# A change to a kernel

A Trainium2 kernel in Tile. Each change is traced through the code before it is run; then its result is given, and at the end why.

## The inputs

From the reference program:

~~~python
D_MODEL = 1024
BATCH = 1
SEQ = 512
DEPTH = 2
GRID_W = 64
CTX_LEN = 256
EPS = 1e-6
NEG_INF = -1e30
ROPE_THETA = 10000.0
Q_BLOCK = 128
DA_HEADS = 4
DA_HEAD_DIM = 64
DA_QK_WIDTH = DA_HEADS * 2 * DA_HEAD_DIM
DA_V_WIDTH = DA_HEADS * 2 * DA_HEAD_DIM
ROPE_AXIS = DA_HEAD_DIM // 2
ROPE_HALF = ROPE_AXIS // 2
SG_CHUNK = 128
SG_GROUPS = 4
SG_WIDTH = 512
SG_GROUP_DIM = SG_WIDTH // SG_GROUPS
NA_HEADS = 8
NA_HEAD_DIM = 64
NA_WIDTH = NA_HEADS * NA_HEAD_DIM
NA_ROWS_MAX = 8
NA_COLS = 16
N_BRANCH = 3
BRANCH_WIDTH = 512
OFF_KA = 0
OFF_VA = OFF_KA + DA_QK_WIDTH
OFF_KC = OFF_VA + DA_V_WIDTH
OFF_VC = OFF_KC + NA_WIDTH
KV_COLS = OFF_VC + NA_WIDTH
OFF_QA = KV_COLS
OFF_QC = OFF_QA + DA_QK_WIDTH
OFF_ZB = OFF_QC + NA_WIDTH
OFF_GATE = OFF_ZB + 2 * SG_WIDTH
IN_COLS = OFF_GATE + N_BRANCH * D_MODEL
N_GROUPS = 4
EXPERTS_PER_GROUP = 8
N_EXPERTS = N_GROUPS * EXPERTS_PER_GROUP
TOP_K = 2
D_EXPERT = 512
MOE_BLOCK = 128
~~~

The reference program's inputs, by name, type and shape:

~~~text
x: float32 [1, 512, 1024]
c: float32 [1, 1024]
ctx: float32 [1, 256, 1024]
c_ctx: float32 [1024]
w_ada: float32 [2, 1024, 6144]
b_ada: float32 [2, 6144]
g_norm_mix: float32 [2, 1024]
g_norm_ffn: float32 [2, 1024]
w_in: float32 [2, 1024, 7168]
da_lambda: float32 [2, 4, 64]
da_subln_g: float32 [2, 128]
sg_ln_g: float32 [2, 512]
sg_ln_b: float32 [2, 512]
sg_w: float32 [2, 4, 128, 128]
sg_b: float32 [2, 4, 128]
na_rpb: float32 [2, 8, 15, 31]
w_branch: float32 [2, 3, 512, 1024]
w_out: float32 [2, 1024, 1024]
moe_w_group: float32 [2, 1024, 4]
moe_b_group: float32 [2, 4]
moe_w_router: float32 [2, 1024, 32]
moe_b_router: float32 [2, 32]
moe_w_gate: float32 [2, 32, 1024, 512]
moe_w_up: float32 [2, 32, 1024, 512]
moe_w_down: float32 [2, 32, 512, 1024]
g_final: float32 [1024]
~~~

## The kernel

This version passes the check below. Parts that the changes do not touch are left out, as marked.

~~~python
import math
from contextlib import ExitStack
import numpy as np
import concourse.bass as bass
import concourse.tile as tile
from concourse import mybir
from concourse.bass import ds
from concourse._compat import with_exitstack
F32 = mybir.dt.float32
F32R = mybir.dt.float32r
BF = mybir.dt.bfloat16
I32 = mybir.dt.int32
AF = mybir.ActivationFunctionType
ALU = mybir.AluOpType
AX = mybir.AxisListType
PSUM = bass.MemoryType.PSUM
DRAM = bass.MemoryType.DRAM
D = 1024
KC = 8
TL = 512
TC = 256
T0 = TL + TC
EPS = 1e-6
NEG = -1e30
NE = 32
NOV = (12, 8)
OOB = 1.0e6
SWAP = [i ^ 16 for i in range(32)]
# ... lines 29 to 31 left out
def backbone(ctx: ExitStack, tc: tile.TileContext, a, out, dbg=None):
    nc = tc.nc
    dbg = dbg or {}
    V, S, G, PE, SP = nc.vector, nc.scalar, nc.gpsimd, nc.tensor, nc.sync
    const = ctx.enter_context(tc.tile_pool(name="const", bufs=1))
    big = ctx.enter_context(tc.tile_pool(name="big", bufs=2))
    dram = ctx.enter_context(tc.tile_pool(name="dram", bufs=1, space=DRAM))
    ctx.enter_context(tc.manual_schedule())
    jp = const.tile([128, 128], F32, name="jp")
    G.iota(jp, pattern=[[1, 128]], base=0, channel_multiplier=-1, allow_small_or_imprecise_dtypes=True)
    ident = const.tile([128, 128], F32, name="ident")
    V.tensor_scalar(ident, jp, 0.0, None, op0=ALU.is_equal)
    tri = const.tile([128, 128], BF, name="tri")
    V.tensor_scalar(tri, jp, 0.0, None, op0=ALU.is_gt)
    ones = const.tile([128, 128], F32, name="ones")
    V.memset(ones, 1.0)
    onesb = const.tile([128, 128], BF, name="onesb")
    V.memset(onesb, 1.0)
    epst = const.tile([128, 1], F32, name="epst")
    V.memset(epst, EPS)
    mhalf = const.tile([128, 1], F32, name="mhalf")
    V.memset(mhalf, -0.5)
    pidx = const.tile([128, 1], F32, name="pidx")
    G.iota(pidx, pattern=[[0, 1]], base=0, channel_multiplier=1, allow_small_or_imprecise_dtypes=True)
    io128 = const.tile([128, 128], F32, name="io128")
    G.iota(io128, pattern=[[1, 128]], base=0, channel_multiplier=0, allow_small_or_imprecise_dtypes=True)
    cvec = const.tile([128, KC, 2], F32, name="cvec")
    SP.dma_start(cvec, a["cond"])
    S.activation(cvec, cvec, AF.Silu)
    vecs = const.tile([128, 5, KC], F32, name="vecs")
    SP.dma_start(vecs, a["gvec"])
    bada = const.tile([128, 2, 48], F32, name="bada")
    SP.dma_start(bada, a["b_ada"])
    gsub = const.tile([128, 2], F32, name="gsub")
    SP.dma_start(gsub, a["gsub"])
    lamv = big.tile([128, 2, 4, 64], F32, tag="big", name="lamv")
    SP.dma_start(lamv, a["lam"].rearrange("(o l) f d -> o l f d", o=1).to_broadcast([128, 2, 4, 64]))
    rbias = const.tile([128, 2, 36], F32, name="rbias")
    SP.dma_start(rbias, a["rbias"].rearrange("(o l) e -> o l e", o=1).to_broadcast([128, 2, 36]))
    modT = [const.tile([128, 2, 48], F32, name=f"mod{l}") for l in range(2)]
    nlam = const.tile([128, 2], F32, name="nlam")
    gpost = const.tile([128, 2], F32, name="gpost")
    lt = big.tile([128, 2, 2, 64], F32, tag="big", name="lt")
    ls = const.tile([128, 2, 2], F32, name="ls")
# ... lines 76 to 85 left out
    hnext = dram.tile([128, KC, T0], F32, name="hnext")
    yd = [[dram.tile([128, 4, T0], F32, name=f"yd{l}{i}") for i in range(3)] for l in range(2)]
    sgd = [dram.tile([TL, 512], F32, name=f"sgd{l}") for l in range(2)]
    xs = [dram.tile([(T0, TL)[l], D], F32, name=f"xs{l}") for l in range(2)]
    yb = [dram.tile([2 * (T0, TL)[l], D], F32, name=f"yb{l}") for l in range(2)]
    def split(hi, lo, x):
        S.copy(hi, x)
        V.tensor_sub(lo, x, hi.bitcast(F32))
    def mm3(ps, parts):
        n = len(parts)
        for i, (lh, ll, rh, rl) in enumerate(parts):
            PE.matmul(ps, lh, rh, start=(i == 0), stop=False)
            PE.matmul(ps, lh, rl, start=False, stop=False)
            PE.matmul(ps, ll, rh, start=False, stop=(i == n - 1))
    def mixer(l, hsrc):
        last = l == 1
        TT = TL if last else T0
        NT = TT // 128
        st = ExitStack()
        wp = st.enter_context(tc.tile_pool(name=f"w{l}", bufs=3))
        p1s = ExitStack()
        p1 = p1s.enter_context(tc.tile_pool(name=f"p1{l}", bufs=1))
        pps = ExitStack()
        pp = pps.enter_context(tc.tile_pool(name=f"pp{l}", bufs=1, space=PSUM))
        mod = modT[l]
        mA = p1.tile([128, 2, KC], F32, name="mA")
# ... lines 112 to 126 left out
        raw, ready, at = {}, {}, {"n": 0}
        def wload(i):
            if i < len(seq) and i not in raw:
                k = seq[i]
                src = {"ada": lambda: a["w_ada"][k[1], k[2]], "in": lambda: a["w_in"][l, k[1]],
                       "out": lambda: a["w_out"][l, k[1]]}[k[0]]()
                t = wp.tile([128, KC, 256], F32, tag="wr", name="wr", bufs=2)
                SP.dma_start(t, src)
                raw[i] = t
        def wsplit(i):
            if i < len(seq) and i not in ready:
                t = raw[i]
                if seq[i][0] == "ada":
                    ready[i] = t
                else:
                    h = wp.tile([128, KC, 256], F32R, tag="wh", name="wh", bufs=2)
                    lo = wp.tile([128, KC, 256], F32R, tag="wl", name="wl", bufs=2)
                    split(h, lo, t)
                    ready[i] = (h, lo)
        def unit(*want):
            i = at["n"]
            assert seq[i] == want, (seq[i], want)
            at["n"] += 1
            for j in range(2):
                wload(i + j)
            wsplit(i)
            return ready[i]
        def ahead():
            i = at["n"]
            wsplit(i)
            if i < len(seq) and seq[i][0] != "ada":
                wload(i + 1)
        def ada(al, n, pool, tagp, tagt):
            w = unit("ada", al, n)
            ps = pool.tile([128, 512], F32, tag=tagp, name="adaps", bufs=3)
            for k in range(KC):
                PE.matmul(ps[:2, :256], cvec[:, k, :], w[:, k, :], start=(k == 0), stop=(k == KC - 1))
            row = wp.tile([2, 256], F32, tag="row", name="row", bufs=2)
            S.copy(row, ps[:2, :256])
            pt = pool.tile([128, 512], F32, tag=tagt, name="adat", bufs=1)
            for j in range(2):
                PE.transpose(pt[:, 2 * j:2 * j + 2], row[:, j * 128:(j + 1) * 128], ident[:2, :2])
            for j in range(2):
                ch = 2 * n + j
                V.tensor_scalar_add(modT[al][:, :, ch], pt[:, 2 * j:2 * j + 2], bada[:, al, ch:ch + 1])
        if l == 0:
            for n in range(8):
                ada(0, n, pp, "pj", "tr")
# ... lines 175 to 178 left out
        for i in range(2):
            t = p1.tile([128, 4, T0], F32, tag="v", name="ht", bufs=2)
            (SP, S)[i].dma_start(t, hsrc[:, 4 * i:4 * i + 4, :])
            ht.append(t)
        psl = pp.tile([128, 512], F32, tag="pj", name="nl", bufs=3)
        psc = pp.tile([128, 512], F32, tag="pj", name="nx", bufs=3)
        for k in range(KC):
            sq = p1.tile([128, T0], F32, tag="sc", name="sq", bufs=4)
# ... lines 187 to 189 left out
        rstd = p1.tile([128, T0], F32, tag="sc", name="rstd", bufs=4)
# ... lines 191 to 193 left out
        xh = big.tile([128, KC, T0], F32R, tag="big", name="xh")
        xl = big.tile([128, KC, T0], F32R, tag="big", name="xl")
        for k in range(KC):
            t = p1.tile([128, T0], F32, tag="sc", name="xn", bufs=4)
# ... lines 198 to 202 left out
        cos = p1.tile([128, TL], F32, name="cos")
        SP.dma_start(cos, a["cos"])
        sin = p1.tile([128, TL], F32, name="sin")
        SP.dma_start(sin, a["sin"])
        Q = [p1.tile([128, 2, 2, T0], F32R, name=f"Q{i}") for i in range(2)]
# ... lines 208 to 210 left out
        def proj_w(w, sub, lo, n, tag="pj"):
            ps = pp.tile([128, 512], F32, tag=tag, name="pj", bufs=3)
            wh, wl = w
            c = slice(sub * 128, sub * 128 + 128)
            mm3(ps[:, :n], [(wh[:, k, c], wl[:, k, c], xh[:, k, lo:lo + n], xl[:, k, lo:lo + n]) for k in range(KC)])
            return ps
        def proj_x(w, nt):
            ps = pp.tile([128, 512], F32, tag="pj", name="pjx", bufs=3)
            wh, wl = w
            c = slice(nt * 128, nt * 128 + 128)
            mm3(ps[:, :256], [(xh[:, k, c], xl[:, k, c], wh[:, k, :], wl[:, k, :]) for k in range(KC)])
            return ps
        vv = p1.tile([128, 6, 512], F32, tag="v", name="vv", bufs=2)
# ... lines 224 to 230 left out
        sgw = p1.tile([128, 2, 4, 128], F32, tag="E", name="sgw", bufs=2)
        S.dma_start(sgw, a["sgw"][l])
        sgb = p1.tile([128, 2, 512], F32, tag="E", name="sgb", bufs=2)
        S.dma_start(sgb, a["sgb"][l].rearrange("(o v) n -> o v n", o=1).to_broadcast([128, 2, 512]))
        lng = p1.tile([128, 512], F32, tag="wT", name="lng", bufs=2)
        S.dma_start(lng, a["sgln"][l, 0:1].to_broadcast([128, 512]))
        lnb = p1.tile([128, 512], F32, tag="wT", name="lnb", bufs=2)
        S.dma_start(lnb, a["sgln"][l, 1:2].to_broadcast([128, 512]))
        for nt in range(NT):
            bs = p1.tile([128, 6], F32, tag="sm", name="bs", bufs=8)
            V.bn_stats(bs, vv[:, nt, :])
            mv = p1.tile([128, 4], F32, tag="sm", name="mv", bufs=8)
# ... lines 243 to 253 left out
        uT = p1.tile([128, 4, T0], F32, tag="v", name="uT", bufs=2)
# ... lines 255 to 264 left out
        for n in range(NT):
            var = 0 if n < 4 else 1
            ps = pp.tile([128, 512], F32, tag="pj", name="sgp", bufs=3)
# ... lines 268 to 270 left out
            t = p1.tile([128, 512], F32, tag="sc", name="sgt", bufs=4)
# ... lines 272 to 281 left out
        def proj_v(u, nm):
            if u in (4, 10):
                vs_[nm] = p1.tile([128, 6, 512], F32, tag="v", name=nm, bufs=2)
            v = vs_[nm]
            w = unit("in", u)
            for nt in range(6):
                if nt == 2:
                    ahead()
                ps = proj_x(w, nt)
                S.copy(v[:, nt, (u % 2) * 256:(u % 2 + 1) * 256], ps[:, :256])
                yield
        def rope(ps):
            sh = p1.tile([128, TL], F32, tag="sc", name="sh", bufs=4)
            V.stream_shuffle(sh, ps, SWAP)
            t = p1.tile([128, TL], F32, tag="sc", name="rt", bufs=4)
            V.tensor_mul(t, ps, cos)
            V.tensor_mul(sh, sh, sin)
            V.tensor_add(t, t, sh)
            return t
        def putq(q, m, dst, src_rows, x):
            S.copy(q[src_rows, m, 0, dst], x)
            V.tensor_sub(q[src_rows, m, 1, dst], x, q[src_rows, m, 0, dst].bitcast(F32))
        def pair(u, i, da, res):
            w = unit("in", u)
            K = p1.tile([128, 2, T0], F32R, tag="K", name="K", bufs=2)
# ... lines 307 to 338 left out
        S_pool = {}
        def da_units(h):
            box = {}
            def make(qb):
                lat = qb < 4
                nk = T0 if lat else TC
                k0 = 0 if lat else TL
                nkt = nk // 128
                c = slice(qb * 128, qb * 128 + 128)
                t = {}
                def A():
                    K, q = kqs[h]
                    if qb == 0:
                        box["y"] = p1.tile([128, T0], F32, tag="ych", name="ych", bufs=1)
                    s = S_pool["p"].tile([128, 2, T0], F32, tag="S", name="S", bufs=1)
                    for m in range(2):
                        b = (512, 256)[m] if lat else TC
                        for (o, n) in ((0, b), (b, nk - b)):
                            if n:
                                mm3(s[:, m, o:o + n], [(q[:, m, 0, c], q[:, m, 1, c], K[:, 0, k0 + o:k0 + o + n],
                                                        K[:, 1, k0 + o:k0 + o + n])])
                    sm = t["sm"] = p1.tile([128, 8], F32, tag="sm", name="sm", bufs=8)
                    V.tensor_reduce(sm[:, 0:2], s[:, :, :nk], axis=AX.X, op=ALU.max)
                    V.tensor_scalar_mul(sm[:, 0:2], sm[:, 0:2], -0.125)
                    e = t["e"] = p1.tile([128, 2, T0], F32, tag="E", name="E", bufs=2)
                    for m in range(2):
                        S.activation(e[:, m, :nk], s[:, m, :nk], AF.Exp, bias=sm[:, m:m + 1], scale=0.125,
                                     accum_out=sm[:, 2 + m:3 + m])
                def B():
                    sm, e = t["sm"], t["e"]
                    V.reciprocal(sm[:, 4:6], sm[:, 2:4])
                    V.tensor_mul(sm[:, 5:6], sm[:, 5:6], nlam[:, l:l + 1])
                    V.tensor_scalar_mul(e[:, 1, :nk], e[:, 1, :nk], sm[:, 5:6])
                    V.scalar_tensor_tensor(e[:, 0, :nk], e[:, 0, :nk], sm[:, 4:5], e[:, 1, :nk],
                                           op0=ALU.mult, op1=ALU.add)
                def C():
                    sm, e = t["sm"], t["e"]
                    wT = p1.tile([128, 6, 128], F32, tag="wT", name="wT", bufs=2)
                    for g in range(0, nkt, 3):
                        n = min(3, nkt - g)
                        tr = pp.tile([128, 512], F32, tag="tr", name="tr", bufs=1)
                        for i in range(n):
                            PE.transpose(tr[:, i * 128:(i + 1) * 128], e[:, 0, (g + i) * 128:(g + i + 1) * 128], ident)
                        dst = wT[:, g:g + n, :].rearrange("p a b -> p (a b)")
                        if g:
                            V.tensor_copy(dst, tr[:, :n * 128])
                        else:
                            S.copy(dst, tr[:, :n * 128])
                    o = pp.tile([128, 512], F32, tag="o", name="o", bufs=1)
                    for i in range(nkt):
                        PE.matmul(o[:, :128], wT[:, i, :], vs_["va"][:, k0 // 128 + i, h * 128:(h + 1) * 128],
                                  start=(i == 0), stop=(i == nkt - 1))
                    yo = t["yo"] = p1.tile([128, 128], F32, tag="yo", name="yo", bufs=2)
                    S.activation(yo, o[:, :128], AF.Square, accum_out=sm[:, 6:7])
                    V.tensor_scalar(sm[:, 6:7], sm[:, 6:7], 1.0 / 128, EPS, op0=ALU.mult, op1=ALU.add)
                    G.tensor_tensor(sm[:, 7:8], sm[:, 6:7], mhalf, op=ALU.pow)
                    V.tensor_scalar_mul(yo, o[:, :128], sm[:, 7:8])
                def Dd():
                    tr = pp.tile([128, 512], F32, tag="tr", name="trq", bufs=1)
                    PE.transpose(tr[:, :128], t["yo"], ident)
                    S.activation(box["y"][:, c], tr[:, :128], AF.Copy, scale=gpost[:, l:l + 1])
                    if qb == NT - 1:
                        G.dma_start(yd[l][0][:, h, :TT], box["y"][:, :TT])
                return A, B, C, Dd
            return [make(qb) for qb in range(NT)]
        VT = ((0, 1), (1, 2), (2, 3), (0, 3))
        def na_units(hp):
            box = {}
            def make(m, j):
                h = 2 * hp + m
                r = slice(m * 64, m * 64 + 64)
                vs = slice(h * 64, h * 64 + 64)
                lat = j < 4
                t = {}
                if lat:
                    segs = (((0, 0, 256), (256, 512, 256)), ((0, 128, 256), (256, 512, 256)),
                            ((0, 256, 512),), ((0, 0, 128), (128, 384, 384)))[j]
                    blocks = [(slice(j * 128, j * 128 + 128), segs, VT[j] + (4, 5))]
                else:
                    blocks = [(slice(TL + b * 128, TL + b * 128 + 128), ((256 * b, 512, 256),), (4, 5)) for b in range(2)]
                nb = len(blocks)
                def A():
                    K, q = kqs[4 + hp]
                    if m == 0 and j == 0:
                        box["y"] = p1.tile([128, T0], F32, tag="ych", name="ych", bufs=1)
                    if j == 0:
                        bt = box["b", m] = p1.tile([128, 3, 256], F32, tag="bias", name="bt", bufs=2)
                        S.dma_start(bt, a["nab"][l, h])
                        V.tensor_scalar_mul(bt, bt, 8.0)
                    s = S_pool["p"].tile([128, 512], F32, tag="S", name="S", bufs=3)
                    for c, segs_, _ in blocks:
                        for o_, k_, n in segs_:
                            mm3(s[:, o_:o_ + n], [(q[:, m, 0, c], q[:, m, 1, c], K[:, 0, k_:k_ + n], K[:, 1, k_:k_ + n])])
                    sm = t["sm"] = p1.tile([128, 8], F32, tag="sm", name="sm", bufs=8)
                    if lat:
                        V.tensor_add(s[:, :256], s[:, :256], box["b", m][:, (0, 1, 1, 2)[j], :])
                    sv = s.rearrange("p (b k) -> p b k", b=nb)
                    V.tensor_reduce(sm[:, 0:nb], sv, axis=AX.X, op=ALU.max)
                    V.tensor_scalar_mul(sm[:, 0:nb], sm[:, 0:nb], -0.125)
                    e = t["e"] = p1.tile([128, 512], F32, tag="E", name="En", bufs=2)
                    ev = t["ev"] = e.rearrange("p (b k) -> p b k", b=nb)
                    for b in range(nb):
                        S.activation(ev[:, b], sv[:, b], AF.Exp, bias=sm[:, b:b + 1], scale=0.125,
                                     accum_out=sm[:, 2 + b:3 + b])
                def B():
                    sm, ev = t["sm"], t["ev"]
                    V.reciprocal(sm[:, 4:4 + nb], sm[:, 2:2 + nb])
                    for b in range(nb):
                        V.tensor_scalar_mul(ev[:, b], ev[:, b], sm[:, 4 + b:5 + b])
                def C():
                    e = t["e"]
                    tr = pp.tile([128, 512], F32, tag="tr", name="tr", bufs=1)
                    for i in range(4):
                        PE.transpose(tr[:, i * 128:(i + 1) * 128], e[:, i * 128:(i + 1) * 128], ident)
                    pT = p1.tile([128, 4, 128], F32, tag="wT", name="pT", bufs=2)
                    (S.copy if j % 2 else V.tensor_copy)(pT.rearrange("p a b -> p (a b)"), tr)
                    if j == 0 or j == 4:
                        box["o"] = pp.tile([128, 512], F32, tag="o", name="o", bufs=1)
                    o = box["o"]
                    i = 0
                    for b, (c, _, vts) in enumerate(blocks):
                        dst = o[:64, c] if lat else o[:64, b * 128:(b + 1) * 128]
                        for ii, vt in enumerate(vts):
                            PE.matmul(dst, vs_["vc"][:, vt, vs], pT[:, i, :], start=(ii == 0), stop=(ii == len(vts) - 1))
                            i += 1
                    ych = box["y"]
                    if j == 3:
                        S.copy(ych[r, 0:128].rearrange("p (o c) -> p o c", o=2),
                               o[:64].rearrange("p (o c) -> p o c", o=8)[:, 0:8:7, :])
                        S.copy(ych[r, 128:512], o[:64, 64:448])
                    if j == 4:
                        S.copy(ych[r, TL:], o[:64, :TC])
                def Dd():
                    if m == 1 and j == (3 if last else 4):
                        G.dma_start(yd[l][2][:, hp, :TT], box["y"][:, :TT])
                return A, B, C, Dd
            return [make(m, j) for m in range(2) for j in range(4 if last else 5)]
        vs_ = {}
        kqs = []
        def one(al, n):
            ada(al, n, pp, "pj", "tr")
            ahead()
            yield
        def work(k):
            if k[0] == "ada":
                return one(k[1], k[2])
            u = k[1]
            if u in (4, 5):
                return proj_v(u, "va")
            if u in (10, 11):
                return proj_v(u, "vc")
            return pair(u, u - 6, True, kqs) if u < 10 else pair(u, u - 8, False, kqs)
# ... lines 491 to 493 left out
        NP = {4: 6, 5: 6, 10: 6, 11: 6}
        def pieces(us):
            for k in us:
                yield from work(k)
        units = []
# ... lines 499 to 504 left out
        S_pool["p"] = sp_s.enter_context(tc.tile_pool(name=f"sda{l}", bufs=1, space=PSUM))
        for i in range(8):
            n = first[i + 1] - first[i]
            np_ = sum(1 if k[0] == "ada" else NP.get(k[1], 3 if last else 4) for k in beside[i])
            fs = pieces(beside[i])
            done = 0
            if i == 4:
                sp_s.close()
                S_pool["p"] = sp_s.enter_context(tc.tile_pool(name=f"sna{l}", bufs=1, space=PSUM))
            for x in range(n):
                k = first[i] + x
                units[k][0]()
                if k >= 1:
                    units[k - 1][2]()
                if k >= 2:
                    units[k - 2][3]()
                while done < np_ * (x + 1) // n:
                    next(fs, None)
                    done += 1
                units[k][1]()
            for _ in fs:
                pass
        N = len(units)
        units[N - 1][2]()
        units[N - 2][3]()
        units[N - 1][3]()
# ... lines 531 to 534 left out
        p2 = p2s.enter_context(tc.tile_pool(name=f"p2{l}", bufs=1))
        pp = p2s.enter_context(tc.tile_pool(name=f"pq{l}", bufs=1, space=PSUM))
        mt = p2.tile([128, KC, T0], F32, name="mt")
        segs = ((0, TL),) if last else ((0, TL), (TL, TC))
        def pw(lw, kk, rhs, rl):
            for o, n in segs:
                ps = pp.tile([128, 512], F32, tag="pg", name="pg", bufs=4)
                mm3(ps[:, :n], [(lw[0](k), lw[1](k), rhs(k, o, n), rl(k, o, n)) for k in range(kk)])
                yield o, n, ps
        braw = {}
        blist = [(i, cp) for i in (1, 0, 2) for cp in range(4)]
        def bpre(x):
            if x < len(blist) and x not in braw:
                i, cp = blist[x]
                t = p2.tile([128, 4, 256], F32, tag="br", name="br", bufs=2)
                SP.dma_start(t, a["w_branch"][l, i, cp])
                braw[x] = t
        for bi, i in enumerate((1, 0, 2)):
            yr = p2.tile([128, 4, T0], F32, tag="y4", name="yr", bufs=4)
            S.dma_start(yr[:, :, :TT], yd[l][i][:, :, :TT])
            yh = p2.tile([128, 4, T0], F32R, tag="y4", name="yh", bufs=4)
            yl = p2.tile([128, 4, T0], F32R, tag="y4", name="yl", bufs=4)
            for k in range(4):
                split(yh[:, k, :TT], yl[:, k, :TT], yr[:, k, :TT])
            for cp in range(4):
# ... lines 560 to 564 left out
                bh = p2.tile([128, 4, 256], F32R, tag="bh", name="bh", bufs=2)
                bl = p2.tile([128, 4, 256], F32R, tag="bl", name="bl", bufs=2)
                split(bh, bl, br)
                for sub in range(2):
# ... lines 569 to 572 left out
                    sg = p2.tile([128, T0], F32, tag="sg", name="sg", bufs=3)
# ... lines 574 to 583 left out
        mh = [p2.tile([128, 4, T0], F32R, tag="y4", name="mh", bufs=4) for _ in range(2)]
        ml = [p2.tile([128, 4, T0], F32R, tag="y4", name="ml", bufs=4) for _ in range(2)]
        for k in range(KC):
            split(mh[k // 4][:, k % 4, :TT], ml[k // 4][:, k % 4, :TT], mt[:, k, :TT])
        hT = big.tile([128, KC, T0], F32, tag="big", name="hT")
        for n4 in range(4):
            w = unit("out", n4)
            for sub in range(2):
# ... lines 592 to 595 left out
                hc = p2.tile([128, T0], F32, tag="sg", name="hc", bufs=3)
# ... lines 597 to 605 left out
    def moe(l, hT):
        last = l == 1
        TT = TL if last else T0
        NT = TT // 128
        nov = NOV[l]
        NB = NE + nov
        mod = modT[l]
        st = ExitStack()
        keep = st.enter_context(tc.tile_pool(name=f"k{l}", bufs=1))
        rs_ = ExitStack()
        rp = rs_.enter_context(tc.tile_pool(name=f"r{l}", bufs=1))
        pp = rs_.enter_context(tc.tile_pool(name=f"rps{l}", bufs=1, space=PSUM))
        segs = ((0, TL),) if last else ((0, TL), (TL, TC))
        rw = rp.tile([128, KC, 36], F32, name="rw")
        S.dma_start(rw, a["rw"][:, l])
        mA = rp.tile([128, 2, KC], F32, name="mA2")
# ... lines 622 to 624 left out
        pn = [pp.tile([128, 512], F32, tag=f"n{i}", name=f"pn{i}") for i in range(len(segs))]
        for k in range(KC):
            sq = rp.tile([128, T0], F32, tag="sq", name="sq", bufs=3)
# ... lines 628 to 630 left out
        rstd = rp.tile([128, T0], F32, name="rstd")
        for (o, n), ps in zip(segs, pn):
            S.activation(rstd[:, o:o + n], ps[:, :n], AF.Sqrt, bias=epst, scale=1.0 / D)
        V.reciprocal(rstd[:, :TT], rstd[:, :TT])
        xn = big.tile([128, KC, T0], F32, tag="big", name="xn2")
        lgp = [pp.tile([128, 512], F32, tag=f"n{i}", name=f"lg{i}") for i in range(len(segs))]
# ... lines 637 to 643 left out
        lgT = rp.tile([36, T0], F32, name="lgT")
        for (o, n), ps in zip(segs, lgp):
            S.copy(lgT[:, o:o + n], ps[:36, :n])
        for nt in range(NT):
            xt = rp.tile([128, D], F32, tag="xt", name="xt", bufs=2)
            for g in range(2):
                tr = pp.tile([128, 512], F32, tag="tr", name="tr", bufs=2)
# ... lines 651 to 654 left out
        lps = pp.tile([128, NT, 36], F32, tag="lt", name="lps")
        for nt in range(NT):
            PE.transpose(lps[:, nt, :], lgT[:, nt * 128:(nt + 1) * 128], ident[:36, :36])
        lg = rp.tile([128, NT, 36], F32, name="lg")
        V.tensor_add(lg, lps, rbias[:, l:l + 1, :].to_broadcast([128, NT, 36]))
        def t_(shape, nm, dt=F32):
            return rp.tile([128] + shape, dt, name=nm)
        def bc(x, n):
            return x.rearrange("p (t o) -> p t o", o=1).to_broadcast([128, NT, n])
# ... lines 664 to 666 left out
        def onehot_first(x, mx, n, nm):
            eq = t_([NT, n], nm + "e")
            V.tensor_tensor(eq, x, bc(mx, n), op=ALU.is_equal)
            V.tensor_mul(eq, eq, dsc[:, None, :n].to_broadcast([128, NT, n]))
            km = t_([NT], nm + "k")
            V.reduce_max(km, eq, axis=AX.X)
            V.tensor_tensor(eq, eq, bc(km, n), op=ALU.is_equal)
            ix = t_([NT], nm + "i")
            V.tensor_scalar(ix, km, -1.0, 8.0, op0=ALU.mult, op1=ALU.add)
            return eq, ix
        glog = lg[:, :, 0:4]
        gmx = t_([NT], "gmx")
        V.reduce_max(gmx, glog, axis=AX.X)
# ... lines 680 to 684 left out
        V.reduce_sum(gw, ge, axis=AX.X)
# ... lines 686 to 712 left out
        topw = keep.tile([128, 2, NT], F32, name="topw")
# ... lines 714 to 717 left out
        pps_ = pp.tile([128, NT, NE], F32, tag="pos", name="pps")
        cps = pp.tile([128, NE], F32, tag="cnt", name="cps")
# ... lines 720 to 731 left out
        V.tensor_scalar(ex, cnt, 128.0, None, op0=ALU.is_gt)
# ... lines 733 to 748 left out
        V.reduce_sum(ebf, cmp, axis=AX.X)
        V.tensor_scalar_min(ebf, ebf, float(NE - 1))
        ebi = keep.tile([128, nov], I32, name="ebi")
        V.tensor_copy(ebi, ebf)
        novi = keep.tile([128, 1], I32, name="novi")
        V.tensor_copy(novi, endc[:, NE - 1:NE])
        ips = pp.tile([128, 3, NB], F32, tag="idx", name="ips")
        tmp = t_([NT, NE], "tmp")
        for k in range(2):
# ... lines 758 to 775 left out
            for nt in range(NT):
                po = rp.tile([128, 128], BF, tag="po", name="po", bufs=4)
                V.tensor_scalar(po, io128, pk[:, nt:nt + 1], None, op0=ALU.is_equal)
                bo = rp.tile([128, 3, NB], BF, tag="bo", name="bo", bufs=4)
# ... lines 780 to 788 left out
        gi = keep.tile([128, NB], I32, name="gi")
        si = keep.tile([128, NB], I32, name="si")
# ... lines 791 to 796 left out
        p = st.enter_context(tc.tile_pool(name=f"m{l}", bufs=1))
        pe_s = ExitStack()
        pp = pe_s.enter_context(tc.tile_pool(name=f"eps{l}", bufs=1, space=PSUM))
        mx = big.tile([128, 6144], F32, tag="big", name="mx")
# ... lines 801 to 806 left out
        KK = (8, 8, 4)
        NRAW, LA = 7, 3
        class Stream:
            def __init__(self, units, dyn):
                self.units, self.dyn = units, dyn
                self.raw, self.par = {}, {}
                self.nl = self.ns = self.nu = 0
            def loads(self, upto):
                while self.nl < min(upto, len(self.units)):
                    e, mat, half = self.units[self.nl]
                    kk = KK[mat] // 2
                    t = p.tile([128, 2048], F32, tag="ew", name="ew", bufs=NRAW)
                    src = wview[mat][ds(e, 1) if self.dyn else slice(e, e + 1), :, half * kk:(half + 1) * kk, :]
                    SP.dma_start(t.rearrange("p (k f) -> p k f", k=kk), src.rearrange("o p k f -> (o p) k f"))
                    self.raw[self.nl] = (t, kk)
                    self.nl += 1
            def splits(self, upto):
                while self.ns < min(upto, len(self.units)):
                    self.loads(self.ns + 1)
                    t, kk = self.raw.pop(self.ns)
                    h = p.tile([128, 2048], F32R, tag="eh", name="eh", bufs=LA + 1)
                    lo = p.tile([128, 2048], F32R, tag="el", name="el", bufs=LA + 1)
                    split(h, lo, t)
                    self.par[self.ns] = (h.rearrange("p (k f) -> p k f", k=kk), lo.rearrange("p (k f) -> p k f", k=kk))
                    self.ns += 1
                    self.loads(self.ns + NRAW)
            def get(self, *want):
                i = self.nu
                assert self.units[i][1:] == want
                self.nu += 1
                self.splits(i + 1)
                w = self.par.pop(i)
                return w
            def ahead(self):
                self.splits(self.nu + LA)
        def gather(t, idx):
            G.indirect_dma_start(out=t, out_offset=None, in_=xs[l],
                                 in_offset=bass.IndirectOffsetOnAxis(ap=idx, axis=0),
                                 bounds_check=TT - 1, oob_is_err=False)
        def xpose(t):
            hi = p.tile([128, KC, 128], F32R, tag="xth", name="xth", bufs=2)
            lo = p.tile([128, KC, 128], F32R, tag="xtl", name="xtl", bufs=2)
            for g in range(2):
                tr = pp.tile([128, 512], F32, tag="tr", name="tr", bufs=2)
                for i in range(4):
                    PE.transpose(tr[:, i * 128:(i + 1) * 128], t[:, 4 * g + i::8], ident)
                s = slice(4 * g, 4 * g + 4)
                split(hi[:, s].rearrange("p a b -> p (a b)"), lo[:, s].rearrange("p a b -> p (a b)"), tr)
            return hi, lo
        def gateup(x, st_, i, mid=None):
            hi, lo = x
            pg = pp.tile([128, 512], F32, tag="g", name="pg", bufs=1)
            pu = pp.tile([128, 512], F32, tag="u", name="pu", bufs=1)
# ... lines 860 to 874 left out
        def hpose(hd):
            tr = pp.tile([128, 512], F32, tag="tr", name="trh", bufs=2)
            for i in range(4):
                PE.transpose(tr[:, i * 128:(i + 1) * 128], hd[:, i::4], ident)
            hi = p.tile([128, 4, 128], F32R, tag="hth", name="hth", bufs=2)
            lo = p.tile([128, 4, 128], F32R, tag="htl", name="htl", bufs=2)
            split(hi.rearrange("p a b -> p (a b)"), lo.rearrange("p a b -> p (a b)"), tr)
            return hi, lo
        def down(hh, st_, i, idx):
            hi, lo = hh
            pd = pp.tile([128, 1024], F32, tag="d", name="pd", bufs=1)
# ... lines 886 to 901 left out
        def order(es):
            r = []
            for x, e in enumerate(es):
                r += [(e, 0, 0), (e, 1, 0), (e, 0, 1), (e, 1, 1)]
                if x:
                    r += [(es[x - 1], 2, 0), (es[x - 1], 2, 1)]
            return r + [(es[-1], 2, 0), (es[-1], 2, 1)]
# ... lines 909 to 917 left out
            def mid():
                if e:
                    box["hh"] = hpose(hd)
# ... lines 921 to 929 left out
        nb = nc.values_load(novi[0:1, 0:1], min_val=0, max_val=nov)
        with tc.For_i(0, nb, 1) as b:
            er = SP.value_load(ebi[0:1, ds(b, 1)], min_val=0, max_val=NE - 1)
            ii = p.tile([128, 2], I32, name="ii")
# ... lines 934 to 940 left out
        for nt in range(NT):
            y2 = p.tile([128, 2, D], F32, tag="ew", name="y2", bufs=NRAW)
# ... lines 943 to 946 left out
            for g in range(2):
                tr = pp.tile([128, 512], F32, tag="tr", name="trc", bufs=2)
# ... lines 949 to 961 left out
        pp = st.enter_context(tc.tile_pool(name="fps", bufs=1, space=PSUM))
        ps = pp.tile([128, 512], F32, name="fp")
# ... lines 964 to 968 left out
        S.activation(rstd, ps, AF.Sqrt, bias=epst, scale=1.0 / D)
# ... lines 970 to 986 left out
def _order():
    oc = [0, 7, 1, 2, 3, 4, 5, 6]
    return np.array([r * 64 + o * 8 + c for o in oc for r in range(8) for c in range(8)])
def _units():
    ka, va, kc, vc, qa, qc, zb, gt = 0, 512, 1024, 1536, 2048, 2560, 3072, 4096
    r = np.arange
    u = [r(zb + 512 + i * 256, zb + 512 + (i + 1) * 256) for i in range(2)]
    u += [r(zb + i * 256, zb + (i + 1) * 256) for i in range(2)]
    u += [r(va + i * 256, va + (i + 1) * 256) for i in range(2)]
    u += [np.concatenate([r(ka + h * 128, ka + (h + 1) * 128), r(qa + h * 128, qa + (h + 1) * 128)]) for h in range(4)]
    u += [r(vc + i * 256, vc + (i + 1) * 256) for i in range(2)]
    u += [np.concatenate([r(kc + h * 128, kc + (h + 1) * 128), r(qc + h * 128, qc + (h + 1) * 128)]) for h in range(4)]
    u += [r(gt + i * 1024 + c * 256, gt + i * 1024 + (c + 1) * 256) for i in (1, 0, 2) for c in range(4)]
    return np.concatenate(u)
def _unit_layout(w, kc):
    n = w.shape[1] // 256
    return np.ascontiguousarray(w.reshape(kc, 128, n, 256).transpose(2, 1, 0, 3))
def _rope():
    t = np.arange(512)
    row = (t // 64).astype(np.float32)
# ... lines 1007 to 1014 left out
    cos = np.tile(cos[o].T, (2, 1))
    sin = np.tile((sin * sgn)[o].T, (2, 1))
    return np.ascontiguousarray(cos, dtype=np.float32), np.ascontiguousarray(sin, dtype=np.float32)
def _na_index():
    def toks(octs):
        return np.array([(r, o * 8 + c) for o in octs for r in range(8) for c in range(8)])
    res = []
    for qo, ko in (((0, 1), (0, 7, 1, 2)), ((2, 3), (1, 2, 3, 4)), ((6, 7), (0, 7, 5, 6))):
        q, k = toks(qo), toks(ko)
        cs = np.clip(q[:, 1] - 8, 0, 48)
        ok = (k[None, :, 1] >= cs[:, None]) & (k[None, :, 1] < cs[:, None] + 16)
        dr = k[None, :, 0] - q[:, None, 0] + 7
        dc = np.clip(k[None, :, 1] - q[:, None, 1] + 15, 0, 30)
        res.append((dr, dc, ok))
    return [np.stack(x) for x in zip(*res)]
def arrays(i):
    i = {k: np.asarray(v) for k, v in i.items()}
    r = {}
    od = _order()
    def tr(x):
        return x.T.reshape(KC, 128, -1).transpose(1, 0, 2)
    r["x"] = np.concatenate([tr(i["x"][0][od]), tr(i["ctx"][0])], axis=2)
# ... lines 1037 to 1052 left out
    nb = i["na_rpb"][:, :, dr, dc]
# ... lines 1054 to 1061 left out
def kernel(**inputs):
# ... lines 1063 to 1069 left out
    for name, v in arr.items():
        feeds[f"in_{name}"] = v
        aps[name] = nc.dram_tensor(f"in_{name}", v.shape, _mybir.dt.from_np(v.dtype), kind="ExternalInput").ap()
    out = nc.dram_tensor("out_0", (128, KC, TL), F32, kind="ExternalOutput").ap()
# ... lines 1074 to 1081 left out
~~~

## The check

Each version is built for the chip and then run in the instruction-level simulator with its race detector on. The run must end, and the outputs must be finite and agree with the reference within bounds. A version can fail by a data race, a semaphore race, a deadlock, NaN or inf, wrong values, a read of memory that it has not written, or a refusal by the build. The simulator fills memory that was never written with NaN and refuses most reads of bytes that still belong to an earlier tile. Tile gives a tile its slot at its first write; tiles of one tag take their slots in the order in which the code first writes them, while other ready work may be reordered; a deadlock over slots is found when the kernel is built.

## Change 1, to the kernel above

~~~diff
--- before.py
+++ after.py
@@ -156,22 +156,28 @@
             wsplit(i)
             if i < len(seq) and seq[i][0] != "ada":
                 wload(i + 1)
-        def ada(al, n, pool, tagp, tagt):
+        late = []
+        def ada_end():
+            while late:
+                al, n, ps, row = late.pop(0)
+                for j in range(2):
+                    PE.transpose(ps[:, 256 + 2 * j:258 + 2 * j], row[:, j * 128:(j + 1) * 128], ident[:2, :2])
+                for j in range(2):
+                    ch = 2 * n + j
+                    V.tensor_scalar_add(modT[al][:, :, ch], ps[:, 256 + 2 * j:258 + 2 * j], bada[:, al, ch:ch + 1])
+        def ada(al, n):
             w = unit("ada", al, n)
-            ps = pool.tile([128, 512], F32, tag=tagp, name="adaps", bufs=3)
+            ps = pp.tile([128, 512], F32, tag="pj", name="adaps", bufs=3)
             for k in range(KC):
                 PE.matmul(ps[:2, :256], cvec[:, k, :], w[:, k, :], start=(k == 0), stop=(k == KC - 1))
             row = wp.tile([2, 256], F32, tag="row", name="row", bufs=2)
             S.copy(row, ps[:2, :256])
-            pt = pool.tile([128, 512], F32, tag=tagt, name="adat", bufs=1)
-            for j in range(2):
-                PE.transpose(pt[:, 2 * j:2 * j + 2], row[:, j * 128:(j + 1) * 128], ident[:2, :2])
-            for j in range(2):
-                ch = 2 * n + j
-                V.tensor_scalar_add(modT[al][:, :, ch], pt[:, 2 * j:2 * j + 2], bada[:, al, ch:ch + 1])
+            ada_end()
+            late.append((al, n, ps, row))
         if l == 0:
             for n in range(8):
-                ada(0, n, pp, "pj", "tr")
+                ada(0, n)
+            ada_end()
         V.tensor_scalar_add(mA, mod[:, :, 8:16], 1.0)
         for s in range(2):
             V.tensor_mul(mA[:, s], mA[:, s], vecs[:, l, :])
@@ -346,11 +352,11 @@
                 nkt = nk // 128
                 c = slice(qb * 128, qb * 128 + 128)
                 t = {}
-                def A():
+                def A1():
                     K, q = kqs[h]
                     if qb == 0:
                         box["y"] = p1.tile([128, T0], F32, tag="ych", name="ych", bufs=1)
-                    s = S_pool["p"].tile([128, 2, T0], F32, tag="S", name="S", bufs=1)
+                    s = t["s"] = S_pool["p"].tile([128, 2, T0], F32, tag="S", name="S", bufs=1)
                     for m in range(2):
                         b = (512, 256)[m] if lat else TC
                         for (o, n) in ((0, b), (b, nk - b)):
@@ -360,6 +366,8 @@
                     sm = t["sm"] = p1.tile([128, 8], F32, tag="sm", name="sm", bufs=8)
                     V.tensor_reduce(sm[:, 0:2], s[:, :, :nk], axis=AX.X, op=ALU.max)
                     V.tensor_scalar_mul(sm[:, 0:2], sm[:, 0:2], -0.125)
+                def A2():
+                    sm, s = t["sm"], t["s"]
                     e = t["e"] = p1.tile([128, 2, T0], F32, tag="E", name="E", bufs=2)
                     for m in range(2):
                         S.activation(e[:, m, :nk], s[:, m, :nk], AF.Exp, bias=sm[:, m:m + 1], scale=0.125,
@@ -371,20 +379,20 @@
                     V.tensor_scalar_mul(e[:, 1, :nk], e[:, 1, :nk], sm[:, 5:6])
                     V.scalar_tensor_tensor(e[:, 0, :nk], e[:, 0, :nk], sm[:, 4:5], e[:, 1, :nk],
                                            op0=ALU.mult, op1=ALU.add)
-                def C():
-                    sm, e = t["sm"], t["e"]
-                    wT = p1.tile([128, 6, 128], F32, tag="wT", name="wT", bufs=2)
-                    for g in range(0, nkt, 3):
-                        n = min(3, nkt - g)
-                        tr = pp.tile([128, 512], F32, tag="tr", name="tr", bufs=1)
-                        for i in range(n):
-                            PE.transpose(tr[:, i * 128:(i + 1) * 128], e[:, 0, (g + i) * 128:(g + i + 1) * 128], ident)
-                        dst = wT[:, g:g + n, :].rearrange("p a b -> p (a b)")
-                        if g:
-                            V.tensor_copy(dst, tr[:, :n * 128])
-                        else:
-                            S.copy(dst, tr[:, :n * 128])
-                    o = pp.tile([128, 512], F32, tag="o", name="o", bufs=1)
+                def T():
+                    e = t["e"]
+                    wT = t["wT"] = p1.tile([128, 6, 128], F32, tag="wT", name="wT", bufs=2)
+                    tr = pp.tile([128, 512], F32, tag="tr", name="tr", bufs=1)
+                    o = t["o"] = pp.tile([128, 512], F32, tag="o", name="o", bufs=1)
+                    for i in range(nkt):
+                        dst = tr[:, i * 128:(i + 1) * 128] if i < 4 else o[:, (i - 2) * 128:(i - 1) * 128]
+                        PE.transpose(dst, e[:, 0, i * 128:(i + 1) * 128], ident)
+                    n = min(nkt, 4)
+                    S.copy(wT[:, :n, :].rearrange("p a b -> p (a b)"), tr[:, :n * 128])
+                    if nkt > 4:
+                        V.tensor_copy(wT[:, 4:, :].rearrange("p a b -> p (a b)"), o[:, 256:])
+                def AV():
+                    sm, o, wT = t["sm"], t["o"], t["wT"]
                     for i in range(nkt):
                         PE.matmul(o[:, :128], wT[:, i, :], vs_["va"][:, k0 // 128 + i, h * 128:(h + 1) * 128],
                                   start=(i == 0), stop=(i == nkt - 1))
@@ -392,14 +400,15 @@
                     S.activation(yo, o[:, :128], AF.Square, accum_out=sm[:, 6:7])
                     V.tensor_scalar(sm[:, 6:7], sm[:, 6:7], 1.0 / 128, EPS, op0=ALU.mult, op1=ALU.add)
                     G.tensor_tensor(sm[:, 7:8], sm[:, 6:7], mhalf, op=ALU.pow)
-                    V.tensor_scalar_mul(yo, o[:, :128], sm[:, 7:8])
-                def Dd():
-                    tr = pp.tile([128, 512], F32, tag="tr", name="trq", bufs=1)
-                    PE.transpose(tr[:, :128], t["yo"], ident)
-                    S.activation(box["y"][:, c], tr[:, :128], AF.Copy, scale=gpost[:, l:l + 1])
+                def Y():
+                    S.activation(t["yo"], t["o"][:, :128], AF.Copy, scale=t["sm"][:, 7:8])
+                def Dd(o):
+                    o = t["o"] if o is None else o
+                    PE.transpose(o[:, 128:256], t["yo"], ident)
+                    S.activation(box["y"][:, c], o[:, 128:256], AF.Copy, scale=gpost[:, l:l + 1])
                     if qb == NT - 1:
                         G.dma_start(yd[l][0][:, h, :TT], box["y"][:, :TT])
-                return A, B, C, Dd
+                return dict(A1=A1, A2=A2, B=B, T=T, AV=AV, Y=Y, D=Dd, t=t)
             return [make(qb) for qb in range(NT)]
         VT = ((0, 1), (1, 2), (2, 3), (0, 3))
         def na_units(hp):
@@ -417,7 +426,7 @@
                 else:
                     blocks = [(slice(TL + b * 128, TL + b * 128 + 128), ((256 * b, 512, 256),), (4, 5)) for b in range(2)]
                 nb = len(blocks)
-                def A():
+                def A1():
                     K, q = kqs[4 + hp]
                     if m == 0 and j == 0:
                         box["y"] = p1.tile([128, T0], F32, tag="ych", name="ych", bufs=1)
@@ -425,16 +434,18 @@
                         bt = box["b", m] = p1.tile([128, 3, 256], F32, tag="bias", name="bt", bufs=2)
                         S.dma_start(bt, a["nab"][l, h])
                         V.tensor_scalar_mul(bt, bt, 8.0)
-                    s = S_pool["p"].tile([128, 512], F32, tag="S", name="S", bufs=3)
+                    s = t["s"] = S_pool["p"].tile([128, 512], F32, tag="S", name="S", bufs=3)
                     for c, segs_, _ in blocks:
                         for o_, k_, n in segs_:
                             mm3(s[:, o_:o_ + n], [(q[:, m, 0, c], q[:, m, 1, c], K[:, 0, k_:k_ + n], K[:, 1, k_:k_ + n])])
                     sm = t["sm"] = p1.tile([128, 8], F32, tag="sm", name="sm", bufs=8)
                     if lat:
                         V.tensor_add(s[:, :256], s[:, :256], box["b", m][:, (0, 1, 1, 2)[j], :])
-                    sv = s.rearrange("p (b k) -> p b k", b=nb)
-                    V.tensor_reduce(sm[:, 0:nb], sv, axis=AX.X, op=ALU.max)
+                    V.tensor_reduce(sm[:, 0:nb], s.rearrange("p (b k) -> p b k", b=nb), axis=AX.X, op=ALU.max)
                     V.tensor_scalar_mul(sm[:, 0:nb], sm[:, 0:nb], -0.125)
+                def A2():
+                    sm = t["sm"]
+                    sv = t["s"].rearrange("p (b k) -> p b k", b=nb)
                     e = t["e"] = p1.tile([128, 512], F32, tag="E", name="En", bufs=2)
                     ev = t["ev"] = e.rearrange("p (b k) -> p b k", b=nb)
                     for b in range(nb):
@@ -445,38 +456,39 @@
                     V.reciprocal(sm[:, 4:4 + nb], sm[:, 2:2 + nb])
                     for b in range(nb):
                         V.tensor_scalar_mul(ev[:, b], ev[:, b], sm[:, 4 + b:5 + b])
-                def C():
+                def T():
                     e = t["e"]
                     tr = pp.tile([128, 512], F32, tag="tr", name="tr", bufs=1)
                     for i in range(4):
                         PE.transpose(tr[:, i * 128:(i + 1) * 128], e[:, i * 128:(i + 1) * 128], ident)
-                    pT = p1.tile([128, 4, 128], F32, tag="wT", name="pT", bufs=2)
-                    (S.copy if j % 2 else V.tensor_copy)(pT.rearrange("p a b -> p (a b)"), tr)
+                    pT = t["pT"] = p1.tile([128, 4, 128], F32, tag="wT", name="pT", bufs=2)
+                    S.copy(pT.rearrange("p a b -> p (a b)"), tr)
+                def AV():
                     if j == 0 or j == 4:
                         box["o"] = pp.tile([128, 512], F32, tag="o", name="o", bufs=1)
-                    o = box["o"]
+                    o, pT = box["o"], t["pT"]
                     i = 0
                     for b, (c, _, vts) in enumerate(blocks):
                         dst = o[:64, c] if lat else o[:64, b * 128:(b + 1) * 128]
                         for ii, vt in enumerate(vts):
                             PE.matmul(dst, vs_["vc"][:, vt, vs], pT[:, i, :], start=(ii == 0), stop=(ii == len(vts) - 1))
                             i += 1
-                    ych = box["y"]
+                def Y():
+                    o, ych = box["o"], box["y"]
                     if j == 3:
                         S.copy(ych[r, 0:128].rearrange("p (o c) -> p o c", o=2),
                                o[:64].rearrange("p (o c) -> p o c", o=8)[:, 0:8:7, :])
                         S.copy(ych[r, 128:512], o[:64, 64:448])
                     if j == 4:
                         S.copy(ych[r, TL:], o[:64, :TC])
-                def Dd():
                     if m == 1 and j == (3 if last else 4):
-                        G.dma_start(yd[l][2][:, hp, :TT], box["y"][:, :TT])
-                return A, B, C, Dd
+                        G.dma_start(yd[l][2][:, hp, :TT], ych[:, :TT])
+                return dict(A1=A1, A2=A2, B=B, T=T, AV=AV, Y=Y, D=None, t=t)
             return [make(m, j) for m in range(2) for j in range(4 if last else 5)]
         vs_ = {}
         kqs = []
         def one(al, n):
-            ada(al, n, pp, "pj", "tr")
+            ada(al, n)
             ahead()
             yield
         def work(k):
@@ -513,21 +525,34 @@
                 S_pool["p"] = sp_s.enter_context(tc.tile_pool(name=f"sna{l}", bufs=1, space=PSUM))
             for x in range(n):
                 k = first[i] + x
-                units[k][0]()
-                if k >= 1:
-                    units[k - 1][2]()
-                if k >= 2:
-                    units[k - 2][3]()
-                while done < np_ * (x + 1) // n:
+                u = units[k]
+                v = units[k - 1] if k else None
+                w = units[k - 2] if k > 1 else None
+                if v:
+                    v["T"]()
+                u["A1"]()
+                if v:
+                    v["AV"]()
+                u["A2"]()
+                if w and w["D"]:
+                    w["D"](v["t"].get("o"))
+                goal = np_ * (x + 1) // n
+                if done < goal:
                     next(fs, None)
                     done += 1
-                units[k][1]()
+                u["B"]()
+                if v:
+                    v["Y"]()
+                while done < goal:
+                    next(fs, None)
+                    done += 1
             for _ in fs:
                 pass
-        N = len(units)
-        units[N - 1][2]()
-        units[N - 2][3]()
-        units[N - 1][3]()
+        u = units[-1]
+        u["T"]()
+        u["AV"]()
+        u["Y"]()
+        ada_end()
         sp_s.close()
         pps.close()
         p1s.close()
~~~

### Trace

1. Hunks in order.
 - `ada`: transposes move from tag `"tr"` into columns 256:260 of the `"pj"` tile `ps`, deferred through the list `late` and `ada_end`.
 - `ada(0, n)` loop: eight calls, then a flush.
 - da `A` splits into `A1` (scores, max) and `A2` (exp). `C` splits into `T`, `AV`, `Y`; `T` puts blocks 4 and 5 in `o[:, 256:512]`.
 - da `Dd(o)`: writes columns 128:256 of an `"o"` tile, where it had its own `"tr"` tile.
 - na: the same split; the output DMA moves into `Y`, and `D=None`.
 - The driver loop: T(k-1), A1(k), AV(k-1), A2(k), D(k-2), one piece, B(k), Y(k-1), more pieces. The tail has T, AV, Y, `ada_end()`.

2. `ada`, first trips. n=0: `ps0` takes a `"pj"` slot, eight matmuls fill `[:2, :256]`, `S.copy` fills `row0`, `late` is empty, then (0,0,ps0,row0) is appended. n=1: `ps1` and `row1` are written, then `ada_end` transposes `row0` into `ps0[:, 256:260]`, and the Vector add reads it. Live at once: two of three `"pj"` and two of two `"row"`. n=2 needs a `"row"` slot: the last reader of `row0` was emitted during n=1. The flush after n=7 writes chunks 14 and 15, and `mA` reads `mod[:, :, 8:16]` only after that.

3. Are the bits of the `ps` bank harmed? The matmul group in `[:2, :256]` has ended and been copied before the transposes, which need `row`. The Trainium skill's PSUM page says `first_mm` clears bits over the bank and not data, and no further accumulation follows in that tile. The transpose output is `[128, 2]` from a `[2, 128]` input with `ident[:2, :2]`, in PSUM, so it is legal.

4. During attention, can the pending `ps` starve `"pj"`? It keeps one slot until the next `ada` or the final `ada_end()`. `proj_v` takes one `ps` per trip and `S.copy` ends its use, so two free slots serve it. Most of `pair` is left out, so its count of live tiles is not shown. With a free pool of slots this closes for the printed users. `late` is new per `mixer` call, and `ada_end()` stands before `pps.close()`.

5. da `T`, a latent unit: `nk=768`, `nkt=6`. i=0..3 go to `tr[:, 0:512]`; i=4 goes to `o[:, 256:384]`, i=5 to `o[:, 384:512]`. `S.copy` moves four blocks and `V.tensor_copy(wT[:, 4:, :]..., o[:, 256:])` moves 256 columns. Context unit: `nkt=2`, so `tr[:, :256]` only, and `o` is first written in `AV`. Every byte read has been written.

6. `AV` accumulates in `o[:, :128]` with `start` at i=0. Clearing the bits leaves columns 256:512 readable. D(k-2) transposes into `o[:, 128:256]` of unit k-1 after that group has ended, and `Y` then reads `o[:, :128]`, still intact. Accesses of different engines to this tile are ordered by Tile, and the stationary operands of its TensorE writes all start at partition 0, so no bank collision follows.

7. Slot of `"o"` (`bufs=1`) between da units. Trip k=2: T(1) first-writes `o1`. The users of `o0` were T(0), AV(0) and Y(0), all emitted by the end of trip 1; D(0) in trip 2 receives `v["t"].get("o")` = `o1`. So `o0` has no later access and is released. A middle trip, k=7 across heads, works the same way, and so does a context unit whose `o` starts in AV.

8. Other tags. `"yo"` has two: `yo1` is written in AV(1) while D(0) still has to read `yo0`, and `yo2` comes in trip 3, after D(0). `"E"`: e(k) starts in A2(k), after T(k-1) read e(k-1). `"S"`: A2(k) follows A1(k) in the same trip, so even one da slot is free by A1(k+1). `"ych"`: the first D of a head follows the DMA emitted in the last D of the previous head.

9. The da-to-na border. At i=4, x=0: v is the last da unit L and w is L-1; AV(L) precedes D(L-1), which uses `o_L`. Y(L) follows. At x=1: v is the first na unit (m=0, j=0) and w is L. What does `v["t"].get("o")` give? The na `AV` stores `box["o"]`, never `t["o"]`, so it gives None, and `o = t["o"] if o is None else o` selects `o_L`.

10. Which comes first in that trip? `v["AV"]()` runs first: j==0, so `box["o"] = pp.tile(... tag="o", name="o", bufs=1)`, and the first `PE.matmul(dst, ...)` is its first write and wants the only slot. `o_L` cannot be released yet: `w["D"]` follows in the code with `PE.transpose(o[:, 128:256], t["yo"], ident)` and a ScalarE read of `o_L`. The release depends on all accessors, these included. The new matmul waits for the release, the release waits for D's transpose, and that transpose stands behind the matmul on the same TensorE stream.

11. Could reordering break the cycle? D(L) needs only `yo_L`, ready since Y(L), so a scheduler free to move it past the blocked matmul could issue it. But the whole kernel runs under `tc.manual_schedule()`, and the stages are hand-interleaved, which points to the written order being kept on each engine. Then nothing after the matmul can free the slot. The passing code gave `Dd` its own `"tr"` tile and never touched an old `"o"` at this point. This is the finding; how far manual scheduling allows movement is not printed.

12. Remaining places. na j=3: Y copies `box["o"]` in the trip before AV of j=4 takes a new tile, so the slot is free. The na output DMA comes after the last `ych` copy in the same `Y`. In layer 1, j stops at 3 and the test `3 if last else 4` agrees. The tail unit is na, with D None. Legality: `AF.Copy` with a `[128, 1]` scale from `sm[:, 7:8]` is a ScalarE pointer operand, written by the GpSimd pow in AV. Banks: 3 `"pj"`, 1 `"tr"`, 1 `"o"`, 3 for the da `"S"` (6144 bytes) make 8, unchanged.

13. Weighing. Arithmetic, shapes and bits close. The one serious fault is the single `"o"` slot at the first na unit after the last da unit, with the old tile still needed by code written after the new tile's first write. If written order holds on TensorE, this would be a slot cycle that the build should find in layer 0; only a scheduler that moves D's transpose ahead would save it. The `"pj"` tile held by `late` is a lesser risk of the same kind. The forecast is a deadlock.

Verdict before the run: it deadlocks (chance of passing: 20 in 100).

### Result

The version deadlocked.

~~~text
DeadlockException: Deadlock detected!
Tile wr_3984 (needed by I-3985, InstDMACopy from kernel.py::134) is waiting for a slot of tag 'wr' (without tag= or offset=, a tile's tag is its name) of pool 'w0' (bufs=2); all of that tag's slots are held by wr_3646, wr_3939.
Tile o_3704 (needed by I-3705, InstMatmult from kernel.py::474) is waiting for a slot of tag 'o' (without tag= or offset=, a tile's tag is its name) of pool 'pp0' (bufs=1); all of that tag's slots are held by o_3654.
If the tiles on a line above must be live at the same time, raise bufs= for their tag or give some of them another tag.
  line 1099, in kernel: with _tile.TileContext(nc) as tc:
~~~

## Trying a fix

Steps 9 and 10 found this fault: `o_3704` (I-3705, line 474) is the first na output tile, and `o_3654` is `o_L`, in the one `o` slot of `pp0`. The `wr_3984` wait is likely secondary. D(L) must receive the new tile instead.

~~~diff
--- before.py
+++ after.py
@@ -467,5 +467,6 @@
                     if j == 0 or j == 4:
                         box["o"] = pp.tile([128, 512], F32, tag="o", name="o", bufs=1)
-                    o, pT = box["o"], t["pT"]
+                    o = t["o"] = box["o"]
+                    pT = t["pT"]
                     i = 0
                     for b, (c, _, vts) in enumerate(blocks):
~~~

D(L) now transposes into columns 128:256 of the first na tile, after the j=0 group in columns 0:128 has ended and before j=1 overwrites 128:256. `o_3654` then has its last use in Y(L), one trip earlier, so its slot comes free. No slot or bank is added. The remaining risk is the `pj` slot kept by `late` beside the left-out part of `pair`; the message shows no wait there, so a pass is likely. Chance of passing: 86 in 100.

The patched version passed the check.

The run confirms that the `o` wait was the fault: the one-place patch also ended the `wr` wait, and the three `pj` slots sufficed with one of them kept by `late`. It was not run on a chip. The patch cures the fault and keeps the change whole; D(L) now shares a tile with the na units, so the j=1 matmul into columns 128:256 waits for its ScalarE read. A second `o` slot would need a ninth bank beside the da `S`.

## Why change 1 failed

The rule that decides is that a tile's slot comes free only after all accesses to it, so with `bufs=1` none of them may stand behind the next tile's first write on an engine that keeps the written order, or wait for something that does. The slot count is in the `pp.tile` call, and the written order comes from the code under `tc.manual_schedule()`. Before the change, `Dd` took its own `"tr"` tile, so no access to an old `"o"` followed the next one's first write.

On a chip. The build stops while the instructions are being ordered, so no program exists and nothing reaches a chip.

The trace in hindsight. Steps 9 and 10 decided it: the None fallback, which only the code shows, and the matmul that blocks the one slot. Both hold. Step 11 left open whether the scheduler might move D's transpose ahead of the matmul; the result settles that it did not. Step 4's doubt about `"pj"` rested on the left-out part of `pair`; the patched version keeps `late` unchanged and passes. The `wr` wait was not forecast.

To carry over. When a pipelined stage is changed to reuse an earlier unit's single-slot tile, check the trip where the unit type changes: no access to the old tile may stand behind the next tile's first write on an engine that keeps the written order, or wait for something that does.
